# Kernel tail reworked: last expert scatter into its own four PSUM banks, with one residual add done on the tensor engine and the final norm re-split across engines

A Trainium2 kernel in raw Bass, reviewed for correctness before it was run.

## The reference

~~~python
import math
import jax, jax.numpy as jnp
from jax import lax
import numpy as np
D_MODEL = 1024
BATCH = 1
SEQ = 256
DEPTH = 2
N_A_LAYERS = (DEPTH + 1) // 2
N_B_LAYERS = DEPTH // 2
N_DENSE = (DEPTH + 1) // 2
N_MOE = DEPTH // 2
MLA_HEADS = 8
QK_NOPE = 128
QK_ROPE = 64
V_HEAD = 128
Q_LORA = 384
KV_LORA = 256
ROPE_THETA = 10000.0
Q_BLOCK = 128
SWA_HEADS = 16
SWA_KV_HEADS = 2
SWA_HEAD_DIM = 64
WINDOW = 128
BLOCK = 128
REL_BUCKETS = 32
REL_MAX_DIST = 128
D_FF = 2816
N_EXPERTS = 8
TOP_K = 2
D_FF_EXPERT = 3584
EPS = 1e-6
NEG_INF = -1e30
kernel_name = "yoco_mla_swa_sink_t5_moe_trunk"
def rmsnorm(x, g):
    xf = x.astype(jnp.float32)
    y = xf * lax.rsqrt(jnp.mean(xf * xf, axis=-1, keepdims=True) + EPS)
    return (y * g.astype(jnp.float32)).astype(x.dtype)
def rope(x, positions):
    half = x.shape[-1] // 2
    inv = ROPE_THETA ** (-jnp.arange(half, dtype=jnp.float32) / half)
    ang = positions.astype(jnp.float32)[..., None] * inv
    if x.ndim == 4:
        ang = ang[:, :, None, :]
    cos, sin = jnp.cos(ang), jnp.sin(ang)
    xf = x.astype(jnp.float32)
    x1, x2 = xf[..., :half], xf[..., half:]
    return jnp.concatenate([x1 * cos - x2 * sin, x2 * cos + x1 * sin], axis=-1).astype(x.dtype)
def t5_bucket(dist):
    n = jnp.maximum(dist, 0)
    max_exact = REL_BUCKETS // 2
    nf = jnp.maximum(n, 1).astype(jnp.float32)
    large = max_exact + (jnp.log(nf / max_exact) / math.log(REL_MAX_DIST / max_exact)
                         * (REL_BUCKETS - max_exact)).astype(jnp.int32)
    large = jnp.minimum(large, REL_BUCKETS - 1)
    return jnp.where(n < max_exact, n, large)
def mla(xn, positions, w_in, g_q, g_kv, w_uq, w_ukv, w_o):
    B, S, _ = xn.shape
    lat = xn @ w_in
    c_q = rmsnorm(lat[..., :Q_LORA], g_q)
    c_kv = rmsnorm(lat[..., Q_LORA:Q_LORA + KV_LORA], g_kv)
    k_rope = rope(lat[..., Q_LORA + KV_LORA:], positions)
    q = (c_q @ w_uq).reshape(B, S, MLA_HEADS, QK_NOPE + QK_ROPE)
    q_nope = q[..., :QK_NOPE]
    q_rope = rope(q[..., QK_NOPE:], positions)
    kv = (c_kv @ w_ukv).reshape(B, S, MLA_HEADS, QK_NOPE + V_HEAD)
    k_nope, v = kv[..., :QK_NOPE], kv[..., QK_NOPE:]
    scale = (QK_NOPE + QK_ROPE) ** -0.5
    nb = S // Q_BLOCK
    k_idx = jnp.arange(S)
    def to_blocks(t):
        return jnp.moveaxis(t.reshape(B, nb, Q_BLOCK, *t.shape[2:]), 1, 0)
    def block(args):
        qn, qr, i = args
        s = (jnp.einsum('bqhd,bkhd->bhqk', qn, k_nope, preferred_element_type=jnp.float32)
             + jnp.einsum('bqhr,bkr->bhqk', qr, k_rope, preferred_element_type=jnp.float32)) * scale
        q_idx = i * Q_BLOCK + jnp.arange(Q_BLOCK)
        s = jnp.where(k_idx[None, :] <= q_idx[:, None], s, NEG_INF)
        p = jax.nn.softmax(s, axis=-1).astype(v.dtype)
        return jnp.einsum('bhqk,bkhd->bqhd', p, v)
    o = lax.map(block, (to_blocks(q_nope), to_blocks(q_rope), jnp.arange(nb)))
    o = jnp.moveaxis(o, 0, 1).reshape(B, S, MLA_HEADS * V_HEAD)
    return o @ w_o
def shared_band_kv(h, positions, kv_g, kv_w, kv_b):
    B, S, _ = h.shape
    nb = S // BLOCK
    kv = rmsnorm(h, kv_g) @ kv_w + kv_b
    kvw = SWA_KV_HEADS * SWA_HEAD_DIM
    k = kv[..., :kvw].reshape(B, S, SWA_KV_HEADS, SWA_HEAD_DIM)
    v = kv[..., kvw:].reshape(B, S, SWA_KV_HEADS, SWA_HEAD_DIM)
    def band(t):
        pad = jnp.zeros((B, BLOCK) + t.shape[2:], t.dtype)
        tb = jnp.concatenate([pad, t], axis=1).reshape(B, nb + 1, BLOCK, *t.shape[2:])
        tb = jnp.concatenate([tb[:, :-1], tb[:, 1:]], axis=2)
        return jnp.moveaxis(tb, 1, 0)
    return band(k), band(v), band(positions)
def swa_sink(xn, positions, k_band, v_band, pos_band, rel_bias, w_q, b_q, sinks, w_o, b_o):
    B, S, _ = xn.shape
    nb = S // BLOCK
    G = SWA_HEADS // SWA_KV_HEADS
    scale = SWA_HEAD_DIM ** -0.5
    q = (xn @ w_q + b_q).reshape(B, nb, BLOCK, SWA_KV_HEADS, G, SWA_HEAD_DIM)
    q = jnp.moveaxis(q, 1, 0)
    qpos = jnp.moveaxis(positions.reshape(B, nb, BLOCK), 1, 0)
    off = jnp.arange(2 * BLOCK) - BLOCK
    rel_idx = jnp.arange(BLOCK)[:, None] - off[None, :]
    struct_ok = (rel_idx >= 0) & (rel_idx < WINDOW)
    sink = sinks.astype(jnp.float32).reshape(SWA_KV_HEADS, G)
    bias_tab = rel_bias.astype(jnp.float32).reshape(REL_BUCKETS, SWA_KV_HEADS, G)
    def block(args):
        qb, kb, vb, qp, kp, i = args
        s = jnp.einsum('bqhgd,bkhd->bhgqk', qb, kb, preferred_element_type=jnp.float32) * scale
        bucket = t5_bucket(qp[:, :, None] - kp[:, None, :])
        s = s + jnp.transpose(bias_tab[bucket], (0, 3, 4, 1, 2))
        valid = struct_ok & ((i * BLOCK + off) >= 0)[None, :]
        s = jnp.where(valid, s, NEG_INF)
        sink_col = jnp.broadcast_to(sink[None, :, :, None, None], s.shape[:-1] + (1,))
        p = jax.nn.softmax(jnp.concatenate([s, sink_col], axis=-1), axis=-1)[..., :-1]
        return jnp.einsum('bhgqk,bkhd->bqhgd', p.astype(vb.dtype), vb)
    o = lax.map(block, (q, k_band, v_band, qpos, pos_band, jnp.arange(nb)))
    o = jnp.moveaxis(o, 0, 1).reshape(B, S, SWA_HEADS * SWA_HEAD_DIM)
    return o @ w_o + b_o
def swiglu(xn, w_gate, w_up, w_down):
    return (jax.nn.silu(xn @ w_gate) * (xn @ w_up)) @ w_down
def moe(xn, w_router, w_gate, w_up, w_down):
    logits = (xn @ w_router).astype(jnp.float32)
    top_val, top_idx = lax.top_k(logits, TOP_K)
    top_w = jax.nn.softmax(top_val, axis=-1)
    gates = jnp.sum(jax.nn.one_hot(top_idx, N_EXPERTS, dtype=jnp.float32) * top_w[..., None], axis=-2)
    def per_seq(args):
        xs, gs = args
        hg = jnp.einsum('sd,edf->sef', xs, w_gate)
        hu = jnp.einsum('sd,edf->sef', xs, w_up)
        hh = jax.nn.silu(hg) * hu * gs[..., None].astype(xs.dtype)
        return jnp.einsum('sef,efd->sd', hh, w_down)
    return lax.map(per_seq, (xn, gates))
def setup_inputs(seed: int = 0) -> dict:
    key = jax.random.key(seed)
    ks = iter(jax.random.split(key, 40))
    f32 = jnp.float32
    def w(shape, fan_in):
        return jax.random.normal(next(ks), shape, f32) * (fan_in ** -0.5)
    def gain(shape):
        return 1.0 + 0.1 * jax.random.normal(next(ks), shape, f32)
    def small(shape, s=0.02):
        return s * jax.random.normal(next(ks), shape, f32)
    x = jax.random.normal(next(ks), (BATCH, SEQ, D_MODEL), f32)
    offset = jax.random.randint(next(ks), (BATCH, 1), 0, 1024, dtype=jnp.int32)
    positions = (offset + jnp.arange(SEQ, dtype=jnp.int32)[None, :]).astype(jnp.int32)
    kvw = SWA_KV_HEADS * SWA_HEAD_DIM
    return {
        "x": x,
        "positions": positions,
        "mla_w_in": w((N_A_LAYERS, D_MODEL, Q_LORA + KV_LORA + QK_ROPE), D_MODEL),
        "mla_g_q": gain((N_A_LAYERS, Q_LORA)),
        "mla_g_kv": gain((N_A_LAYERS, KV_LORA)),
        "mla_w_uq": w((N_A_LAYERS, Q_LORA, MLA_HEADS * (QK_NOPE + QK_ROPE)), Q_LORA),
        "mla_w_ukv": w((N_A_LAYERS, KV_LORA, MLA_HEADS * (QK_NOPE + V_HEAD)), KV_LORA),
        "mla_w_o": w((N_A_LAYERS, MLA_HEADS * V_HEAD, D_MODEL), MLA_HEADS * V_HEAD),
        "kv_g": gain((D_MODEL,)),
        "kv_w": w((D_MODEL, 2 * kvw), D_MODEL),
        "kv_b": small((2 * kvw,)),
        "swa_w_q": w((N_B_LAYERS, D_MODEL, SWA_HEADS * SWA_HEAD_DIM), D_MODEL),
        "swa_b_q": small((N_B_LAYERS, SWA_HEADS * SWA_HEAD_DIM)),
        "swa_sinks": small((N_B_LAYERS, SWA_HEADS), 0.5),
        "swa_w_o": w((N_B_LAYERS, SWA_HEADS * SWA_HEAD_DIM, D_MODEL), SWA_HEADS * SWA_HEAD_DIM),
        "swa_b_o": small((N_B_LAYERS, D_MODEL)),
        "rel_bias": small((REL_BUCKETS, SWA_HEADS), 0.5),
        "g_attn": gain((DEPTH, D_MODEL)),
        "g_ffn": gain((DEPTH, D_MODEL)),
        "ffn_w_gate": w((N_DENSE, D_MODEL, D_FF), D_MODEL),
        "ffn_w_up": w((N_DENSE, D_MODEL, D_FF), D_MODEL),
        "ffn_w_down": w((N_DENSE, D_FF, D_MODEL), D_FF),
        "moe_w_router": w((N_MOE, D_MODEL, N_EXPERTS), D_MODEL),
        "moe_w_gate": w((N_MOE, N_EXPERTS, D_MODEL, D_FF_EXPERT), D_MODEL),
        "moe_w_up": w((N_MOE, N_EXPERTS, D_MODEL, D_FF_EXPERT), D_MODEL),
        "moe_w_down": w((N_MOE, N_EXPERTS, D_FF_EXPERT, D_MODEL), D_FF_EXPERT),
        "g_final": gain((D_MODEL,)),
    }
def reference(x, positions, mla_w_in, mla_g_q, mla_g_kv, mla_w_uq, mla_w_ukv, mla_w_o,
              kv_g, kv_w, kv_b, swa_w_q, swa_b_q, swa_sinks, swa_w_o, swa_b_o, rel_bias,
              g_attn, g_ffn, ffn_w_gate, ffn_w_up, ffn_w_down,
              moe_w_router, moe_w_gate, moe_w_up, moe_w_down, g_final):
    h = x
    k_band = v_band = pos_band = None
    for l in range(DEPTH):
        xn = rmsnorm(h, g_attn[l])
        if l < N_A_LAYERS:
            a = l
            h = h + mla(xn, positions, mla_w_in[a], mla_g_q[a], mla_g_kv[a],
                        mla_w_uq[a], mla_w_ukv[a], mla_w_o[a])
        else:
            b = l - N_A_LAYERS
            if b == 0:
                k_band, v_band, pos_band = shared_band_kv(h, positions, kv_g, kv_w, kv_b)
            h = h + swa_sink(xn, positions, k_band, v_band, pos_band, rel_bias,
                             swa_w_q[b], swa_b_q[b], swa_sinks[b], swa_w_o[b], swa_b_o[b])
        xn = rmsnorm(h, g_ffn[l])
        if l % 2 == 0:
            j = l // 2
            h = h + swiglu(xn, ffn_w_gate[j], ffn_w_up[j], ffn_w_down[j])
        else:
            j = l // 2
            h = h + moe(xn, moe_w_router[j], moe_w_gate[j], moe_w_up[j], moe_w_down[j])
    return rmsnorm(h, g_final)
_drawn_inputs = setup_inputs
def setup_inputs(seed=0):
    import zlib
    import numpy as np
    out = dict(_drawn_inputs(seed))
    spreads = {}
    factors = {'swa_b_q': 5.837, 'swa_sinks': 7.107}
    for name, (base, spread) in spreads.items():
        noise = np.random.default_rng([zlib.crc32(name.encode()), seed]).standard_normal(out[name].shape)
        drawn = base * np.exp(spread * noise) if base else spread * noise
        out[name] = __import__('jax').numpy.asarray(drawn.astype(out[name].dtype))
    for name, factor in factors.items():
        out[name] = (out[name] * factor).astype(out[name].dtype)
    return out
~~~

## The kernel before

This version passed the check below.

Parts that the change does not touch are left out, as marked.

~~~python
from contextlib import ExitStack
import numpy as np
import concourse.bass as bass
from concourse import mybir
ALU = mybir.AluOpType
ACT = mybir.ActivationFunctionType
AX = mybir.AxisListType
F32 = mybir.dt.float32
F32R = mybir.dt.float32r
BF16 = mybir.dt.bfloat16
I32 = mybir.dt.int32
U32 = mybir.dt.uint32
P = 128
D = 1024
KD = D // P
S = 256
TT = S // P
EPS = 1e-6
NEG = -1e30
MH, NOPE, ROPE, VH = 8, 128, 64, 128
HALF = ROPE // 2
QL, KVL = 384, 256
MLA_SCALE = float((NOPE + ROPE) ** -0.5)
AH, KVH, HD = 16, 2, 64
G = AH // KVH
SWA_SCALE = float(HD ** -0.5)
WINDOW = 128
BUCKETS = 32
DFF = 2816
FC = 512
FCH = (DFF + FC - 1) // FC
NE, DFE = 8, 3584
HALF_F = DFE // 2
CH = HALF_F // 4
TILES = HALF_F // P
Q = 32
SLOTS = 96
NARROW = 64
REST = SLOTS - NARROW
SWEEPS = -(-S // SLOTS)
ITEMS_MAX = NE * SWEEPS
LASTQ = 256
RANK_AT = (0, 2, 7, 3, 6, 4, 5, 1)
RING = 7
SLOT = 4096
PIECE = DFE
LAPS = RING * SLOT // PIECE
FIRST_AT = 6
THIRDS = SLOTS // Q
LOOP_HEAD_AT = 144
C_ID, C_TRI, C_ONE, C_MLA, C_WIN, C_IOTA = 0, 128, 256, 384, 768, 1024
C_E8 = C_IOTA + SLOTS
C_THR = C_E8 + NE
C_INV = C_THR + 1
C_KEY = C_INV + HALF
C_RANK = C_KEY + NE
C_NEXT = C_RANK + NE
C_N = C_NEXT + SLOTS
V_GA0, V_GA1, V_GF0, V_GF1, V_KVG, V_GQ, V_GKV, V_KVB, V_BQ = 0, 8, 16, 24, 32, 40, 43, 45, 46
V_N = V_BQ + G
MAGIC = 1.5 * 2.0 ** 23
TWO_PI = 2 * np.pi
# ... lines 63 to 65 left out
PI_LO = float(np.nextafter(np.float32(np.pi), np.float32(0)))
def constants():
# ... lines 68 to 82 left out
    c[:, C_THR] = np.tile(np.array(thr, np.float32), P // BUCKETS)
# ... lines 84 to 230 left out
def build(nc, x, positions, w_in, g_q, g_kv, w_uq, w_ukv, w_o, kv_g, kv_w, kv_b, swa_w_q, swa_b_q,
          swa_sinks, swa_w_o, swa_b_o, rel_bias, g_attn, g_ffn, f_gate, f_up, f_down, w_router,
          e_gate, e_up, e_down, g_final, consts, out):
    with ExitStack() as ctx:
        at = {}
        def sb(name, shape, dt=F32):
            t = ctx.enter_context(nc.sbuf_tensor(name, shape, dt))
# ... lines 238 to 241 left out
        ps = ctx.enter_context(nc.psum_tensor("ps", [P, 8, 512], F32))
        s = Semaphores(lambda name: ctx.enter_context(nc.semaphore(name)))
# ... lines 244 to 282 left out
        MLA_DEAD = used[0]
# ... lines 284 to 293 left out
        QK_BANK = (2, 3, 6, 7, 6, 7, 6, 7)
# ... lines 295 to 304 left out
        fhhT_lo = over("fhhT_lo", [P, 6, S], "arena", 6 * S)
        xT_hi = over("xT_hi", [P, KD, S], "xT", 0)
        xT_lo = over("xT_lo", [P, KD, S], "xT2", 0)
        w_hi = over("w_hi", [P, 2, SLOT // 2], "ring", 5 * SLOT)
        w_lo = over("w_lo", [P, 2, SLOT // 2], "ring", 6 * SLOT)
        fhh = carve(2 * FC, "p (a n) -> p a n", a=2)
        fsg = carve(2 * FC, "p (a n) -> p a n", a=2)
        BIAS0 = used[0]
        assert BIAS0 + AH * P == MLA_DEAD
        bias0 = carve(AH * P, "p (k n) -> p k n", k=AH)
        bias1 = carve(AH * S, "p (k n) -> p k n", k=AH)
        onehot = sb("onehot", [P, 2, 3, P], BF16)
        assert used[0] <= 12288
        posq_i = sb("posq_i", [P, S], I32)
        posq = sb("posq", [P, S])
        posk_i = sb("posk_i", [P, 96], I32)
        posk = sb("posk", [P, 96])
        tabs_h = sb("tabs_h", [P, 2, 64])
        tabs = sb("tabs", [P, 64])
        tab_parts = sb("tab_parts", [P, 3, 64], BF16)
        used[0] = 0
        SCATTER_BANK = (6, 7, 6, 7)
        SWO_BANK = (5, 3, 4, 7)
        HT_BANK = (0, 1, 6, 0)
        GATHER_BANK, DOWN_BANK = 4, 6
        Q_BANK = (0, 5, 5, 5)
        SCORE_BANK, SOUT_BANK = (2, 3, 4, 7), 6
        def head_at(n):
            return 4 * (n // 4) + (0, 2, 1, 3)[n % 4]
        sqT = carve(G * S, "p (k n) -> p k n", k=G)
        skT = carve(S)
        sv = carve(TT * P, "p (t n) -> p t n", t=TT)
        spT = carve(4 * 3 * P, "p (k n) -> p k n", k=4)
        assert used[0] <= BIAS0
        used[0] = BIAS0 + AH * 3 * P
        sstat = carve(8 * 2 * AH, "p (a b n) -> p a b n", a=8, b=2)
        soT = xT2
        bo_row = xn[:, 0, :]
        used[0] = 0
        sel = carve(TT * SLOTS, "p (t n) -> p t n", t=TT)
        selg = carve(TT * SLOTS, "p (t n) -> p t n", t=TT)
        sgt = carve(TT * P, "p (t n) -> p t n", t=TT)
        xgT = carve(KD * SLOTS, "p (k n) -> p k n", k=KD)
        at_ysb = used[0]
        ysb = carve(D)
# ... lines 350 to 361 left out
        AHEAD_B = {KD - 2: arena[:, at_ysb:at_ysb + PIECE]}
        AHEAD_C = {LAPS + 5: early_row[:]}
        AHEAD_A = {LAPS + 6: arena[:, early:early + PIECE], LAPS + 7: arena[:, early + PIECE:early + 2 * PIECE]}
        AHEAD = {**AHEAD_A, **AHEAD_B, **AHEAD_C}
        OUTSIDE = len(AHEAD)
        BIAS_ROUNDS = S // 8
# ... lines 368 to 391 left out
        NU = len(units)
# ... lines 393 to 430 left out
        DENSE = len(stream)
# ... lines 432 to 453 left out
        NP = len(pieces)
# ... lines 455 to 513 left out
        def _(sp):
            sp.dma_start(h[:, 0, :], x[0, 0:P, :]).then_inc(s.x_loaded0, 16)
            sp.dma_start(ident, consts[:, C_ID:C_ID + P]).then_inc(s.ident_loaded, 16)
            sp.dma_start(h[:, 1, :], x[0, P:2 * P, :]).then_inc(s.x_loaded1, 16)
            for n, (name, src, k, cols, _, _) in enumerate(stream):
# ... lines 519 to 567 left out
                        sp.dma_start(piece(m, first), piece_of_expert(m, expert)).then_inc(landing(m, first), 16)
                    else:
                        src, mid = piece_of_expert(m, expert), PIECE // 2
                        sp.dma_start(piece(m, first)[:, 0:mid], src[:, 0:mid]).then_inc(landing(m, first), 16)
                        sp.dma_start(piece(m, first)[:, mid:PIECE], src[:, mid:PIECE]).then_inc(s.tail_landed, 16)
            load_item(0, 0, True)
            sp.wait_ge(s.counts_ready, 1)
            sp.wait_ge(s.order_ready, 1)
            with sp.Fori(1, NE) as i:
                load_item(i, sp.value_load(order[0:1, bass.ds(i, 1)], min_val=0, max_val=NE - 1), False)
            items = sp.value_load(n_items[0:1, 0:1], min_val=NE, max_val=ITEMS_MAX)
            for sweep in range(1, SWEEPS):
                with sp.If(items > sweep * NE):
                    with sp.Fori(0, NE) as e:
                        load_item(e + sweep * NE, sp.value_load(order[0:1, bass.ds(e, 1)], min_val=0, max_val=NE - 1), False)
                with sp.Else():
                    sp.nop()
            rows = out[0].rearrange("(t p) d -> t p d", p=P)
            sp.wait_ge(s.row_done, 1)
            sp.dma_start(rows[0], xn[:, 0, :]).then_inc(s.out_stored, 16)
            sp.wait_ge(s.row_done, 2)
            sp.dma_start(rows[1][:, 0:512], xn[:, 1, 0:512]).then_inc(s.out_stored, 16)
            sp.wait_ge(s.out_stored, 48)
        @block.gpsimd
        def _(pool):
            more = [
                (posq_i[:], positions[0:1, :].to_broadcast([P, S])),
                (kvb_row[:], kv_b[P:2 * P].rearrange("(a n) -> a n", a=1)),
                (wr[:, 0:KD, :], w_router[0].rearrange("(k p) e -> p k e", p=P)),
                (sinks_h[:], swa_sinks[0:1, :].to_broadcast([P, AH])),
            ]
            for kk in range(4):
                more.append((posk_i[32 * kk:32 * kk + 32, 0:64], positions[0:1, 64 * kk:64 * kk + 64].to_broadcast([32, 64])))
                more.append((posk_i[32 * kk:32 * kk + 32, 64:96], positions[0:1, 32 * kk:32 * kk + 32].to_broadcast([32, 32])))
            done = [0]
            def rstd(dst, src, n=1):
                done[0] += 1
                pool.wait_ge(s.ms_ready, done[0])
                nc.gpsimd.tensor_tensor(stat[:, dst:dst + n], stat[:, src:src + n], minus_half[:, 0:n], ALU.pow).then_inc(s.rstd_ready, 1)
            def rstd_rows():
                for t in range(TT):
                    rstd(4 + t, 2 + t)
            def rstd_of_halves(n, t):
                pool.wait_ge(s.half_squares, 4 * n + 2 * t + 1)
                nc.gpsimd.tensor_scalar(stat[:, 10 + t:11 + t], stat[:, 6 + t:7 + t], EPS, None, ALU.add).then_inc(s.eps_added, 1)
                rstd(4 + t, 2 + t)
            nc.gpsimd.memset(minus_half[:], -0.5).then_inc(s.pool_chain, 1)
# ... lines 615 to 631 left out
            for n in range(2):
                for t in range(TT):
                    rstd_of_halves(n, t)
            pool.wait_ge(s.sv_mm, 2)
            pool.dma_start(bo_row, swa_b_o[0:1, :].to_broadcast([P, D])).then_inc(s.rel_loaded, 16)
            pool.wait_ge(s.rel_loaded, 16 * 9)
            pool.wait_ge(s.xn_ready, 6)
            pool.wait_ge(s.xn_ready_a, 4)
            for t in range(TT):
                nc.gpsimd.tensor_tensor(h[:, t, :], h[:, t, :], bo_row, ALU.add).then_inc(s.bo_added, 1)
            pool.wait_ge(s.swo_mm, 2)
            for v in (slots[:, :, ITEMS_MAX:ITEMS_MAX + 1], ):
                nc.gpsimd.memset(v, -1.0).then_inc(s.cleared, 1)
            for v in (gates[:, :, ITEMS_MAX:ITEMS_MAX + 1], sgt[:]):
                nc.gpsimd.memset(v, 0.0).then_inc(s.cleared, 1)
            rstd_rows()
            pool.wait_ge(s.gu_read, KD - 1 + 6)
            pool.dma_start(gfin, g_final.rearrange("(a n) -> a n", a=1).to_broadcast([P, D])).then_inc(s.rel_loaded, 16)
            rstd_of_halves(2, 0)
            rstd_of_halves(2, 1)
        @block.scalar
        def _(act):
            def squares(t):
                act.activation(xn[:, t, :], h[:, t, :], ACT.Square, accum_out=stat[:, t:t + 1]).then_inc(s.ssq_ready, 1)
            loads = [
                (vecs[V_GA0:V_GA0 + 16, :], g_attn.rearrange("a (k n) -> (a k) n", n=P)),
                (vecs[V_GF0:V_GF0 + 16, :], g_ffn.rearrange("a (k n) -> (a k) n", n=P)),
                (vecs[V_KVG:V_KVG + 8, :], kv_g.rearrange("(k n) -> k n", n=P)),
                (vecs[V_GQ:V_GQ + 3, :], g_q[0].rearrange("(k n) -> k n", n=P)),
                (vecs[V_GKV:V_GKV + 2, :], g_kv[0].rearrange("(k n) -> k n", n=P)),
                (vecs[V_KVB:V_KVB + 1, :], kv_b[0:P].rearrange("(k n) -> k n", n=P)),
                (vecs[V_BQ:V_BQ + G, 0:HD], swa_b_q[0, 0:512].rearrange("(k n) -> k n", n=HD)),
                (vecs[V_BQ:V_BQ + G, HD:P], swa_b_q[0, 512:1024].rearrange("(k n) -> k n", n=HD)),
            ]
            for dst, src in loads:
                act.dma_start(dst, src).then_inc(s.smalls_loaded, 16)
            act.dma_start(pos_i[:], positions[0].rearrange("(t p) -> p t", p=P), allow_slow_non_contiguous=True).then_inc(s.pos_loaded, 16)
            def square_half(t, half, done, count, junk):
                act.wait_ge(done, count)
                act.activation(junk, h[:, t, half * 512:(half + 1) * 512], ACT.Square, scale=D ** -0.5,
                               accum_out=stat[:, 6 + 2 * half + t:7 + 2 * half + t]).then_inc(s.half_squares, 1)
            def mean_of_halves(n, t):
                act.wait_ge(s.half_squares, 4 * n + 2 * t + 2)
                act.wait_ge(s.eps_added, 2 * n + t + 1)
                act.activation(stat[:, 2 + t:3 + t], stat[:, 8 + t:9 + t], ACT.Identity, bias=stat[:, 10 + t:11 + t]).then_inc(s.ms_ready, 1)
            def scale_upper(n, t):
                act.wait_ge(s.rstd_ready, 5 + 2 * n + t)
                act.activation(xn[:, t, 512:D], h[:, t, 512:D], ACT.Copy, scale=stat[:, 4 + t:5 + t]).then_inc(s.xn_ready_a, 1)
            act.wait_ge(s.x_loaded0, 16)
            squares(0)
# ... lines 682 to 688 left out
            for t in range(TT):
                act.wait_ge(s.latq_mm, t + 1)
                act.activation(cq[:, t, :], ps[:, 4 + t, 0:QL], ACT.Square, accum_out=stat[:, t:t + 1]).then_inc(s.ssq_ready, 1)
            for t in range(TT):
                act.wait_ge(s.latkv_mm, t + 1)
                act.activation(ckv[:, t, :], ps[:, 6 + t, 0:KVL], ACT.Square, accum_out=stat[:, 6 + t:7 + t]).then_inc(s.ssq_ready, 1)
            def wo_hi_part(n):
                half, k = n // 2, 4 * (n % 2)
# ... lines 697 to 700 left out
            for u in range(8):
                if u == 2:
                    act.wait_ge(s.cT_mm, 2)
                    for k in range(2):
                        act.activation(ckvT[:, k, :], ps[:, 0, k * S:(k + 1) * S], ACT.Copy, scale=gcol(V_GKV, k)).then_inc(s.ckvT_ready, 1)
                    act.wait_ge(s.cT_mm, 3)
                    act.copy(krT, ps[:, 1, 0:S]).then_inc(s.krT_ready, 1)
# ... lines 708 to 717 left out
            for i in range(MH + 1):
                if i < MH:
                    act.wait_ge(s.negmax_ready, 2 * i + 2)
                    st = mstat[:, i, :]
                    act.activation(probs[:, i, 0:P], probs[:, i, 0:P], ACT.Exp, scale=MLA_SCALE, bias=st[:, 2:3],
                                   accum_out=st[:, 4:5]).then_inc(s.exp_ready, 1)
                    act.activation(probs[:, i, P:3 * P], probs[:, i, P:3 * P], ACT.Exp, scale=MLA_SCALE, bias=st[:, 3:4],
                                   accum_out=st[:, 5:6]).then_inc(s.exp_ready, 1)
                if i >= 1:
                    act.wait_ge(s.pT_mm, i)
# ... lines 728 to 779 left out
            def sexp(i):
# ... lines 781 to 783 left out
                act.activation(bias0[:, i, :], bias0[:, i, :], ACT.Exp, bias=sstat[:, 1, 0, i:i + 1],
                               accum_out=sstat[:, 4, 0, i:i + 1]).then_inc(s.sexp_ready, 1)
                act.activation(bias1[:, i, :], bias1[:, i, :], ACT.Exp, bias=sstat[:, 1, 1, i:i + 1],
                               accum_out=sstat[:, 4, 1, i:i + 1]).then_inc(s.sexp_ready, 1)
            def spT_evac(n):
                act.wait_ge(s.spT_mm, n + 1)
# ... lines 790 to 827 left out
            for t in range(TT):
                act.wait_ge(s.h_attn1, 2 * t + 2)
                act.activation(xn[:, t, :], h[:, t, :], ACT.Square, accum_out=stat[:, t:t + 1]).then_inc(s.ssq_ready, 1)
                act.wait_ge(s.ssq_ready, 7 + t)
                act.copy(xn[:, t, :], h[:, t, :]).then_inc(s.xn_ready, 1)
            act.wait_ge(s.gate_arg, 1)
            act.activation(rt[:, :, 49:50], rt[:, :, 48:49], ACT.Exp).then_inc(s.gate_exp, 1)
# ... lines 835 to 852 left out
            def act_item(i, narrow):
                n = 2 if narrow else THIRDS
                act.activation(stat[0:1, 12:13], cst[0:1, C_ONE:C_ONE + 1], ACT.Silu)
                for a in range(2):
                    for j in range(n):
                        silu_part(i, a, j, n)
                act.wait_ge(s.sgt_mm, i + 2)
                act.copy(sgt[0:SLOTS].rearrange("p t n -> p (t n)"), ps[0:SLOTS, 7, 0:S]).then_inc(s.sgt_ready, 1)
                act.wait_ge(s.gath_mm, i + 3)
                upper_xgT(1)
                act.wait_ge(s.down_mm, i * (2 * TILES) + (2 * TILES + 1))
                if narrow:
                    act.copy(ysb[0:NARROW, 0:512], ps[0:NARROW, DOWN_BANK, :]).then_inc(s.y_ready_a, 1)
                    return
                act.copy(ysb[NARROW:SLOTS, 512:1024], ps[SLOTS:P, DOWN_BANK, :]).then_inc(s.act_chain, 1)
                act.copy(ysb[0:SLOTS, 0:512], ps[0:SLOTS, DOWN_BANK, :]).then_inc(s.y_ready_a, 1)
            with act.Fori(0, items) as i:
                many = act.value_load(wide[0:1, bass.ds(i, 1)], min_val=0, max_val=1)
                with act.If(many > 0):
                    act_item(i, False)
                with act.Else():
                    act_item(i, True)
            for t in range(TT):
                for half in range(2):
                    square_half(t, half, s.h_final, 2 * t + half + 1, xT[:].rearrange("p k n -> p (k n)")[:, half * 512:(half + 1) * 512])
                mean_of_halves(2, t)
            orow = out[0].rearrange("(t p) d -> t p d", p=P)
            act.wait_ge(s.gained_last, 1)
            act.wait_ge(s.rstd_ready, 12)
            act.activation(xn[:, 1, 512:D], xn[:, 1, 512:D], ACT.Copy, scale=stat[:, 5:6]).then_inc(s.row_done_a, 1)
            act.wait_ge(s.row_done_a, 1)
            act.dma_start(orow[1][:, 512:D], xn[:, 1, 512:D]).then_inc(s.out_stored, 16)
        @block.tensor
        def _(pe):
            def rows_to_T(n, t, off):
                pe.wait_ge(s.xn_ready, 2 * n + t + 1)
                for k in range(KD):
                    if k == 4 and n >= 1:
                        pe.wait_ge(s.xn_ready_a, 2 * (n - 1) + t + 1)
                    mm = pe.transpose(ps[:, off + 2 * t + k // 4, (k % 4) * P:(k % 4 + 1) * P], xn[:, t, k * P:(k + 1) * P], ident)
                mm.then_inc(s.xT_mm, 1)
            pe.wait_ge(s.ident_loaded, 16)
            rows_to_T(0, 0, 0)
            pe.wait_ge(s.smalls_loaded, 16 * 8)
            pe.transpose(ps[:, 4, 0:V_N], vecs[:], ident[0:V_N, 0:V_N]).then_inc(s.vecT_mm, 1)
            rows_to_T(0, 1, 0)
            pe.wait_ge(s.vecT_ready, 1)
# ... lines 900 to 1035 left out
            wo_product(1, 1, range(KD))
            def ffn_passes(out, lhs, rhs_hi, rhs_lo, nk, first, last, t):
                c = slice(t * P, (t + 1) * P)
                for k in range(nk):
# ... lines 1040 to 1168 left out
            def sprobs_T(n):
# ... lines 1170 to 1174 left out
                pe.transpose(ps[:, n % 2, P:2 * P], bias1[:, i, 0:P], ident)
                pe.transpose(ps[:, n % 2, 2 * P:3 * P], bias1[:, i, P:2 * P], ident).then_inc(s.spT_mm, 1)
            def spv(p):
                pe.wait_ge(s.spT_ready, 2 * p + 2)
# ... lines 1179 to 1187 left out
            def quad_scores(q):
                sscores(4 * q)
                sscores(4 * q + 2)
            def swo_product(n, tiles, first, last):
                t, half = n // 2, n % 2
                w = w_of("swo%d" % half)
# ... lines 1194 to 1283 left out
            def gather(between=None):
# ... lines 1285 to 1292 left out
                mm.then_inc(s.gath_mm, 1)
            def wide_step(bank, slots, left, right, first, last):
                thirds = [slots[:, 32 * j:32 * j + 32] for j in range(3)]
                for j in range(3):
# ... lines 1297 to 1302 left out
            def products(i, kind, k, narrow, first_item):
# ... lines 1304 to 1306 left out
                piece_here(pe, i, m, first_item)
                if kind == "g" and k == 0:
                    pe.wait_ge(s.xgT_ready_v, i + 2)
                if kind == "g" and k == (4 if narrow else 0):
                    pe.wait_ge(s.xgT_ready_a, i + 2)
                first, last = k == 0, k == KD - 1
                for a in range(2):
                    for j in range(n):
                        if kind == "u" and first:
                            pe.wait_ge(s.sg_ready, i * (2 * THIRDS) + done_at(a, j, n))
                        lhs = xgT[:, k, Q * j:Q * j + Q]
                        for q in range(4):
                            c0 = (4 * a + q) * CH
                            mm = pe.matmul(ps[Q * q:Q * q + Q, bank_of(a, j), 0:CH], lhs, w[:, c0:c0 + CH], start=first, stop=last)
                        if last:
                            mm.then_inc(s.gate_mm if kind == "g" else s.up_mm, step_of(a, j, n))
                if not last:
                    mm.then_inc(s.gu_read, 1)
            def scatter(i, t, last=False, nothing=False):
                if t == 0:
                    pe.wait_ge(s.y_ready_a, i + 1)
                    pe.wait_ge(s.y_ready_v, i + 1)
                    pe.wait_ge(s.sgt_ready, i + 1)
                for half in range(2):
                    j = 2 * t + half
                    if t == 1 and last:
                        pe.wait_ge(s.h_final, half + 1)
                    elif t == 1:
                        pe.wait_ge(s.h_added, i * 4 + (half + 2))
                    pe.matmul(ps[:, SCATTER_BANK[j], :], sgt[0:SLOTS, t, :],
                              cst[0:SLOTS, 0:512] if nothing else ysb[0:SLOTS, half * 512:(half + 1) * 512],
                              start=True, stop=True).then_inc(s.scat_mm, 1)
            def scatter_T(i):
                pe.wait_ge(s.selg_ready, i * 2 + 3)
                pe.wait_ge(s.h_added, i * 4 + 5)
                pe.transpose(ps[0:SLOTS, 7, 0:P], selg[:, 0, :], ident)
                pe.transpose(ps[0:SLOTS, 7, P:2 * P], selg[:, 1, :], ident).then_inc(s.sgt_mm, 1)
            def down(i, half, j, narrow, first_item):
                r = half * TILES + j
                for m in down_pieces(r):
                    if r == 0 or m not in down_pieces(r - 1):
                        piece_here(pe, i, m, first_item)
                if in_tail(r) and not in_tail(r - 1):
                    pe.wait_ge(s.tail_landed, i * 16 + 16)
                if r == 0:
                    pe.wait_ge(s.sgt_ready, i + 2)
                if j == 0:
                    pe.wait_ge(s.hhT_ready, i * 2 + (half + 1))
# ... lines 1355 to 1385 left out
                    down(i, 0, j, narrow, first)
                pe.wait_ge(s.sel_ready, i * 2 + 5)
                pe.wait_ge(s.hhT_ready, i * 2 + 2)
                gather()
                for j in range(TILES):
                    down(i, 1, j, narrow, first)
            many = pe.value_load(wide[0:1, 0:1], min_val=0, max_val=1)
            with pe.If(many < 1):
                pe_item(0, True, True)
            with pe.Else():
                pe_item(0, False, True)
            with nc.Fori(1, items, engines=[mybir.EngineType.PE], hint_back_edge=True,
                         head_slot={mybir.EngineType.PE: LOOP_HEAD_AT}) as i:
                many = pe.value_load(wide[0:1, bass.ds(i, 1)], min_val=0, max_val=1)
                with pe.If(many < 1):
                    pe_item(i, True, False)
                with pe.Else():
                    pe_item(i, False, False)
            scatter(items, 0, True)
            scatter(items, 1, True)
        @block.vector
        def _(dve):
            chain = [0]
            def link(ins):
                chain[0] += 1
                ins.then_inc(s.dve_chain, 1)
                dve.wait_ge(s.dve_chain, chain[0])
            squares, norms = [0], [0]
            def mean_squares(dst, src, width, n=1, tiles=1):
                squares[0] += tiles
                norms[0] += 1
                dve.wait_ge(s.ssq_ready, squares[0])
                dve.tensor_scalar(stat[:, dst:dst + n], stat[:, src:src + n], 1.0 / width, EPS, ALU.mult, ALU.add).then_inc(s.ms_ready, 1)
            def norm_rows(t, gain=None):
                mean_squares(2 + t, t, D)
                dve.wait_ge(s.rstd_ready, norms[0])
                if gain is None:
                    dve.tensor_scalar(xn[:, t, :], h[:, t, :], stat[:, 4 + t:5 + t], None, ALU.mult).then_inc(s.xn_ready, 1)
                else:
                    dve.scalar_tensor_tensor(out=xn[:, t, :], in0=h[:, t, :], scalar=stat[:, 4 + t:5 + t], in1=gain,
                                             op0=ALU.mult, op1=ALU.mult).then_inc(s.xn_ready, 1)
            def scale_lower(t):
                norms[0] += 1
                dve.wait_ge(s.rstd_ready, norms[0])
                dve.tensor_scalar(xn[:, t, 0:512], h[:, t, 0:512], stat[:, 4 + t:5 + t], None, ALU.mult).then_inc(s.xn_ready, 1)
            def evac_xT(n, t, off, dst, gain):
                dve.wait_ge(s.xT_mm, 2 * n + t + 1)
# ... lines 1433 to 1461 left out
            mean_squares(8, 0, QL, 2, 2)
            dve.wait_ge(s.rstd_ready, 3)
            for t in range(TT):
                dve.tensor_scalar(cq[:, t, :], ps[:, 4 + t, 0:QL], stat[:, 12 + t:13 + t], None, ALU.mult).then_inc(s.cq_ready, 1)
            dve.wait_ge(s.cT_mm, 1)
            for k in range(3):
                dve.tensor_scalar(cqT[:, k, :], ps[:, k // 2, (k % 2) * S:(k % 2 + 1) * S], gcol(V_GQ, k), None, ALU.mult).then_inc(s.cqT_ready, 1)
            mean_squares(10, 6, KVL, 2, 2)
            dve.wait_ge(s.rstd_ready, 4)
            for t in range(TT):
                dve.tensor_scalar(ckv[:, t, :], ps[:, 6 + t, 0:KVL], stat[:, 14 + t:15 + t], None, ALU.mult).then_inc(s.ckv_ready, 1)
            dve.wait_ge(s.sincos_ready, 2)
            for t in range(TT):
# ... lines 1475 to 1491 left out
            for t in range(TT):
# ... lines 1493 to 1505 left out
                link(dve.tensor_tensor(b, x1, sin, ALU.mult))
                dve.tensor_tensor(o[:, :, HALF:ROPE], a, b, ALU.add).then_inc(s.qrope_ready, 1)
                dve.wait_ge(s.qrope_ready, 2 * t + 2)
            dve.wait_ge(s.qrT_mm, 1)
            for k in range(4):
                dve.tensor_copy(qrT[:, k, :], ps[:, 4 + k // 2, (k % 2) * S:(k % 2 + 1) * S]).then_inc(s.qrT_ready, 1)
            def mla_max(i):
                dve.wait_ge(s.score_mm, i + 1)
                st = mstat[:, i, :]
                dve.tensor_tensor(probs[:, i, :], ps[:, i % 4, 0:3 * P], cst[:, C_MLA:C_MLA + 3 * P], ALU.add).then_inc(s.s_ready, 1)
                dve.wait_ge(s.s_ready, i + 1)
                dve.tensor_reduce(st[:, 0:1], probs[:, i, 0:P], AX.X, ALU.max, negate=True)
# ... lines 1518 to 1551 left out
            def add_out(n, mm, done, bank=(0, 1, 2, 3)):
                t, half = n // 2, n % 2
                dve.wait_ge(mm, n + 1)
                hv = h[:, t, half * 512:(half + 1) * 512]
                dve.tensor_tensor(hv, hv, ps[:, bank[n], :], ALU.add).then_inc(done, 1)
            def w_lo_part(q):
                w, hi, lo = unit_of_weights(q)
# ... lines 1559 to 1592 left out
            def bias_out(r):
                dve.wait_ge(s.bias_mm, r + 1)
                for dst, c0, nj, m, n in ((bias1, 0, 2, C_WIN, S), (bias0, 128, 1, C_WIN + P, P)):
                    src = ps[:, 7, c0:c0 + nj * 64].rearrange("p (j k h) -> p j k h", j=nj, k=4)
                    mask = cst[:, m:m + n].rearrange("p (k j) -> p j k", k=4)[:, nj * r:nj * r + nj, :]
                    o = dst.rearrange("p h (k j) -> p j k h", k=4)[:, nj * r:nj * r + nj]
                    dve.tensor_tensor(o, src, mask.unsqueeze(3).to_broadcast([P, nj, 4, AH]), ALU.add).then_inc(s.bias_ready, 1)
            def ffn_hidden(c, t):
                n = f_cols(c)
# ... lines 1602 to 1613 left out
            def ffn_add(n):
# ... lines 1615 to 1618 left out
                if before:
                    dve.wait_ge(s.fh_added, before[-1] + 1)
                dve.tensor_tensor(hv, hv, ps[:, 5 + n % 2, :], ALU.add).then_inc(s.fh_added, 1)
            for q in range(1, NU):
                if q >= 2:
# ... lines 1624 to 1650 left out
            def swa_scores(q):
                for i in range(4 * q, 4 * q + 4):
                    dve.wait_ge(s.sscore_mm, i + 1)
                    b = SCORE_BANK[i % 4]
                    dve.scalar_tensor_tensor(out=bias0[:, i, :], in0=ps[:, b, 0:P], scalar=SWA_SCALE, in1=bias0[:, i, :],
                                             op0=ALU.mult, op1=ALU.add).then_inc(s.ss_ready, 1)
                    dve.scalar_tensor_tensor(out=bias1[:, i, :], in0=ps[:, b, P:3 * P], scalar=SWA_SCALE, in1=bias1[:, i, :],
                                             op0=ALU.mult, op1=ALU.add).then_inc(s.ss_ready, 1)
                c = slice(4 * q, 4 * q + 4)
                dve.wait_ge(s.ss_ready, 8 * q + 8)
# ... lines 1661 to 1685 left out
            def evac_hT(t, half):
                dve.wait_ge(s.hT_mm, 2 * t + half + 1)
                src = ps[:, HT_BANK[2 * t + half], :].rearrange("p (k n) -> p k n", k=4)
                dve.tensor_copy(xT[:, 4 * half:4 * half + 4, t * P:(t + 1) * P], src).then_inc(s.hT_ready, 1)
            add_out(0, s.swo_mm, s.h_attn1, SWO_BANK)
            add_out(1, s.swo_mm, s.h_attn1, SWO_BANK)
# ... lines 1692 to 1713 left out
            link(dve.tensor_tensor(o2, e8, idx[:, :, 1:2].to_broadcast([P, TT, NE]), ALU.is_equal))
            dve.tensor_tensor(mask, o1, o2, ALU.add).then_inc(s.route_mask, 1)
            link(dve.tensor_tensor(z[:, :, 0:1], top[:, :, 1:2], top[:, :, 0:1], ALU.subtract))
            dve.wait_ge(s.rstd_ready, norms[0])
            dve.tensor_tensor(z[:, :, 0:1], z[:, :, 0:1], stat[:, 4:6].unsqueeze(2), ALU.mult).then_inc(s.gate_arg, 1)
            dve.wait_ge(s.route_cum_mm, 1)
            cum = rt[:, :, 64:72]
            link(dve.scalar_tensor_tensor(out=cum, in0=ps[:, 1, 0:TT * NE].rearrange("p (t n) -> p t n", t=TT), scalar=1.0, in1=mask,
                                          op0=ALU.add, op1=ALU.mult))
            for t in range(TT):
                dve.tensor_scalar(sel[:, t, :], cst[:, C_NEXT:C_NEXT + SLOTS], cum[:, t, 0:1], stat[:, 4 + t:5 + t], ALU.is_equal, ALU.mult).then_inc(s.sel_ready, 1)
            dve.wait_ge(s.route_cum_mm, 2)
            counts = ps[:, 3, 0:8]
# ... lines 1727 to 1766 left out
            items = dve.value_load(n_items[0:1, 0:1], min_val=NE, max_val=ITEMS_MAX)
            def add_rows(i, j, done=s.h_added):
                t, half = j // 2, j % 2
                dve.wait_ge(s.scat_mm, i * 4 + (j + 2))
                hv = h[:, t, half * 512:(half + 1) * 512]
                dve.tensor_tensor(hv, hv, ps[:, SCATTER_BANK[j], :], ALU.add).then_inc(done, 1)
            def dve_item(i, narrow):
                n = 2 if narrow else THIRDS
# ... lines 1775 to 1780 left out
                for t in range(TT):
                    dve.tensor_scalar(sel[:, t, :], iota, slots[:, t, bass.ds(i + 1, 1)], stat[:, 4 + t:5 + t], ALU.is_equal, ALU.mult).then_inc(s.sel_ready, 1)
                def gated(a, j):
                    b = bank_of(a, j)
# ... lines 1785 to 1794 left out
                        gated(a, j)
                        turned(a, j - 1)
                    turned(a, n - 1)
                dve.wait_ge(s.gath_first, i + 3)
                dve.tensor_tensor(xgT[:, 0:4, :], ps[:, GATHER_BANK, 0:4 * SLOTS].rearrange("p (k n) -> p k n", k=4),
                                  vecT[:, V_GF1:V_GF1 + 4].unsqueeze(2).to_broadcast([P, 4, SLOTS]), ALU.mult).then_inc(s.xgT_ready_v, 1)
                dve.wait_ge(s.down_mm, i * (2 * TILES) + (2 * TILES + 1))
                if narrow:
                    dve.tensor_copy(ysb[0:NARROW, 512:1024], ps[64:64 + NARROW, DOWN_BANK + 1, :]).then_inc(s.y_ready_v, 1)
                else:
                    dve.tensor_copy(ysb[0:NARROW, 512:768], ps[0:NARROW, DOWN_BANK + 1, 0:LASTQ]).then_inc(s.y_last, 1)
                    dve.tensor_copy(ysb[0:NARROW, 768:1024], ps[64:64 + NARROW, DOWN_BANK + 1, 0:LASTQ]).then_inc(s.y_ready_v, 1)
            with dve.Fori(0, items) as i:
                many = dve.value_load(wide[0:1, bass.ds(i, 1)], min_val=0, max_val=1)
                with dve.If(many > 0):
                    dve_item(i, False)
                with dve.Else():
                    dve_item(i, True)
            for j in range(4):
                add_rows(items, j, s.h_final)
            dve.wait_ge(s.rel_loaded, 16 * 10)
            dve.wait_ge(s.h_final, 4)
            dve.tensor_tensor(xn[:, 1, 512:D], h[:, 1, 512:D], gfin[:, 512:D], ALU.mult).then_inc(s.gained_last, 1)
            for t, c in ((0, slice(0, D)), (1, slice(0, 512))):
                norms[0] += 1
                dve.wait_ge(s.rstd_ready, norms[0])
                dve.scalar_tensor_tensor(out=xn[:, t, c], in0=h[:, t, c], scalar=stat[:, 4 + t:5 + t], in1=gfin[:, c],
                                         op0=ALU.mult, op1=ALU.mult).then_inc(s.row_done, 1)
_INS = ["x", "positions", "mla_w_in", "mla_g_q", "mla_g_kv", "mla_w_uq", "mla_w_ukv", "mla_w_o", "kv_g", "kv_w", "kv_b",
        "swa_w_q", "swa_b_q", "swa_sinks", "swa_w_o", "swa_b_o", "rel_bias", "g_attn", "g_ffn", "ffn_w_gate", "ffn_w_up",
        "ffn_w_down", "moe_w_router", "moe_w_gate", "moe_w_up", "moe_w_down", "g_final"]
def kernel(**inputs):
    import concourse.bacc as bacc
    from concourse.bass_utils import run_bass_kernel_spmd
    nc = bacc.Bacc("TRN2", target_bir_lowering=False, num_devices=1)
    arrays, args = {}, []
    for name in _INS:
        a = np.ascontiguousarray(inputs[name])
        arrays["in_" + name] = a
        args.append(nc.dram_tensor("in_" + name, a.shape, mybir.dt.from_np(a.dtype), kind="ExternalInput").ap())
    arrays["consts"] = constants()
    args.append(nc.dram_tensor("consts", (P, C_N), F32, kind="ExternalInput").ap())
    args.append(nc.dram_tensor("out_0", (1, S, D), F32, kind="ExternalOutput").ap())
    build(nc, *args)
    r = run_bass_kernel_spmd(nc, [arrays], core_ids=[0])
    return r.results[0]["out_0"]
~~~

## The change

The change shortens the tail after the last expert item. The last four scatter products go to separate banks 0 to 3, so none waits for an earlier bank to be drained, and the residual of the last quarter is put into its bank early by an identity matmul. ScalarE then squares that quarter straight from PSUM while VectorE multiplies it by the final gain. The epsilon add moves from GpSimd to VectorE, and row 0 is scaled in two halves around it.

~~~diff
--- before.py
+++ after.py
@@ -323,8 +323,9 @@
         tabs = sb("tabs", [P, 64])
         tab_parts = sb("tab_parts", [P, 3, 64], BF16)
         used[0] = 0
         SCATTER_BANK = (6, 7, 6, 7)
+        LAST_BANK = (0, 1, 2, 3)
         SWO_BANK = (5, 3, 4, 7)
         HT_BANK = (0, 1, 6, 0)
         GATHER_BANK, DOWN_BANK = 4, 6
         Q_BANK = (0, 5, 5, 5)
@@ -582,11 +583,11 @@
                         load_item(e + sweep * NE, sp.value_load(order[0:1, bass.ds(e, 1)], min_val=0, max_val=NE - 1), False)
                 with sp.Else():
                     sp.nop()
             rows = out[0].rearrange("(t p) d -> t p d", p=P)
-            sp.wait_ge(s.row_done, 1)
+            sp.wait_ge(s.row_done, 2)
             sp.dma_start(rows[0], xn[:, 0, :]).then_inc(s.out_stored, 16)
-            sp.wait_ge(s.row_done, 2)
+            sp.wait_ge(s.row_done, 3)
             sp.dma_start(rows[1][:, 0:512], xn[:, 1, 0:512]).then_inc(s.out_stored, 16)
             sp.wait_ge(s.out_stored, 48)
         @block.gpsimd
         def _(pool):
@@ -646,10 +647,9 @@
                 nc.gpsimd.memset(v, 0.0).then_inc(s.cleared, 1)
             rstd_rows()
             pool.wait_ge(s.gu_read, KD - 1 + 6)
             pool.dma_start(gfin, g_final.rearrange("(a n) -> a n", a=1).to_broadcast([P, D])).then_inc(s.rel_loaded, 16)
-            rstd_of_halves(2, 0)
-            rstd_of_halves(2, 1)
+            rstd_rows()
         @block.scalar
         def _(act):
             def squares(t):
                 act.activation(xn[:, t, :], h[:, t, :], ACT.Square, accum_out=stat[:, t:t + 1]).then_inc(s.ssq_ready, 1)
@@ -871,12 +871,16 @@
                 with act.If(many > 0):
                     act_item(i, False)
                 with act.Else():
                     act_item(i, True)
-            for t in range(TT):
-                for half in range(2):
-                    square_half(t, half, s.h_final, 2 * t + half + 1, xT[:].rearrange("p k n -> p (k n)")[:, half * 512:(half + 1) * 512])
-                mean_of_halves(2, t)
+            junk = xT[:].rearrange("p k n -> p (k n)")[:, 0:512]
+            for j in range(3):
+                square_half(j // 2, j % 2, s.h_final, j + 1, junk)
+                if j == 1:
+                    mean_of_halves(2, 0)
+            act.wait_ge(s.scat_mm, items * 4 + 5)
+            act.activation(junk, ps[:, LAST_BANK[3], :], ACT.Square, scale=D ** -0.5, accum_out=stat[:, 9:10]).then_inc(s.half_squares, 1)
+            mean_of_halves(2, 1)
             orow = out[0].rearrange("(t p) d -> t p d", p=P)
             act.wait_ge(s.gained_last, 1)
             act.wait_ge(s.rstd_ready, 12)
             act.activation(xn[:, 1, 512:D], xn[:, 1, 512:D], ACT.Copy, scale=stat[:, 5:6]).then_inc(s.row_done_a, 1)
@@ -1321,18 +1325,16 @@
                         if last:
                             mm.then_inc(s.gate_mm if kind == "g" else s.up_mm, step_of(a, j, n))
                 if not last:
                     mm.then_inc(s.gu_read, 1)
-            def scatter(i, t, last=False, nothing=False):
+            def scatter(i, t, nothing=False):
                 if t == 0:
                     pe.wait_ge(s.y_ready_a, i + 1)
                     pe.wait_ge(s.y_ready_v, i + 1)
                     pe.wait_ge(s.sgt_ready, i + 1)
                 for half in range(2):
                     j = 2 * t + half
-                    if t == 1 and last:
-                        pe.wait_ge(s.h_final, half + 1)
-                    elif t == 1:
+                    if t == 1:
                         pe.wait_ge(s.h_added, i * 4 + (half + 2))
                     pe.matmul(ps[:, SCATTER_BANK[j], :], sgt[0:SLOTS, t, :],
                               cst[0:SLOTS, 0:512] if nothing else ysb[0:SLOTS, half * 512:(half + 1) * 512],
                               start=True, stop=True).then_inc(s.scat_mm, 1)
@@ -1400,10 +1402,17 @@
                 with pe.If(many < 1):
                     pe_item(i, True, False)
                 with pe.Else():
                     pe_item(i, False, False)
-            scatter(items, 0, True)
-            scatter(items, 1, True)
+            pe.wait_ge(s.h_added, items * 4 + 1)
+            pe.matmul(ps[:, LAST_BANK[3], :], ident, h[:, 1, 512:D], start=True, stop=False)
+            pe.wait_ge(s.y_ready_a, items + 1)
+            pe.wait_ge(s.y_ready_v, items + 1)
+            pe.wait_ge(s.sgt_ready, items + 1)
+            for j in range(4):
+                t, half = j // 2, j % 2
+                pe.matmul(ps[:, LAST_BANK[j], :], sgt[0:SLOTS, t, :], ysb[0:SLOTS, half * 512:(half + 1) * 512],
+                          start=(j < 3), stop=True).then_inc(s.scat_mm, 1)
         @block.vector
         def _(dve):
             chain = [0]
             def link(ins):
@@ -1809,18 +1818,30 @@
                 with dve.If(many > 0):
                     dve_item(i, False)
                 with dve.Else():
                     dve_item(i, True)
-            for j in range(4):
-                add_rows(items, j, s.h_final)
             dve.wait_ge(s.rel_loaded, 16 * 10)
-            dve.wait_ge(s.h_final, 4)
-            dve.tensor_tensor(xn[:, 1, 512:D], h[:, 1, 512:D], gfin[:, 512:D], ALU.mult).then_inc(s.gained_last, 1)
-            for t, c in ((0, slice(0, D)), (1, slice(0, 512))):
-                norms[0] += 1
-                dve.wait_ge(s.rstd_ready, norms[0])
+            def with_eps(t):
+                dve.wait_ge(s.half_squares, 8 + 2 * t + 1)
+                dve.tensor_scalar(stat[:, 10 + t:11 + t], stat[:, 6 + t:7 + t], EPS, None, ALU.add).then_inc(s.eps_added, 1)
+            def out_rows(t, c):
                 dve.scalar_tensor_tensor(out=xn[:, t, c], in0=h[:, t, c], scalar=stat[:, 4 + t:5 + t], in1=gfin[:, c],
                                          op0=ALU.mult, op1=ALU.mult).then_inc(s.row_done, 1)
+            for j in range(3):
+                t, half = j // 2, j % 2
+                dve.wait_ge(s.scat_mm, items * 4 + (j + 2))
+                hv = h[:, t, half * 512:(half + 1) * 512]
+                dve.tensor_tensor(hv, hv, ps[:, LAST_BANK[j], :], ALU.add).then_inc(s.h_final, 1)
+            with_eps(0)
+            dve.wait_ge(s.scat_mm, items * 4 + 5)
+            dve.tensor_tensor(xn[:, 1, 512:D], ps[:, LAST_BANK[3], :], gfin[:, 512:D], ALU.mult).then_inc(s.gained_last, 1)
+            dve.wait_ge(s.h_final, 3)
+            dve.wait_ge(s.rstd_ready, 11)
+            out_rows(0, slice(0, 512))
+            with_eps(1)
+            out_rows(0, slice(512, D))
+            dve.wait_ge(s.rstd_ready, 12)
+            out_rows(1, slice(0, 512))
 _INS = ["x", "positions", "mla_w_in", "mla_g_q", "mla_g_kv", "mla_w_uq", "mla_w_ukv", "mla_w_o", "kv_g", "kv_w", "kv_b",
         "swa_w_q", "swa_b_q", "swa_sinks", "swa_w_o", "swa_b_o", "rel_bias", "g_attn", "g_ffn", "ffn_w_gate", "ffn_w_up",
         "ffn_w_down", "moe_w_router", "moe_w_gate", "moe_w_up", "moe_w_down", "g_final"]
 def kernel(**inputs):
~~~

## The check

The check is the build for the chip, then a run in the instruction-level simulator with its race detector on. The run must end, and the outputs must be finite and agree with the reference within bounds. The ways it can end:

A. it passes
B. a data race: two accesses to the same memory (SBUF, PSUM or DRAM) that nothing orders, a PSUM bank conflict among them
C. a semaphore race: a wait that different increments can meet, or an increment or clear that is not ordered with a wait and can change what the wait sees
D. deadlock or hang: instructions wait on each other for ever, whether the build finds the cycle, the simulator stops, or the run times out
E. NaN or inf turns up in an output or on the way
F. wrong values: finite, but they differ from the reference by more than the check allows
G. a read of memory that was never written or still holds another tile's data, or an access out of bounds
H. the build refuses the kernel: no space, an operand or instruction that the hardware rules do not allow, or a check of the builder such as low-precision accumulation
I. the chip stops the program with an error

## The review, before the run

**Semaphore counts**
- `scat_mm`: the loop's waits `i * 4 + (j + 2)` imply a base of 1, so the loop ends at `items*4 + 1`. The four new matmuls reach `items*4 + 5`, which ScalarE and VectorE both await.
- `h_added` also has base 1. `pe.wait_ge(s.h_added, items * 4 + 1)` equals the last `scatter_T` wait, so it is reachable. It orders the identity matmul's read of `h[:, 1, 512:D]` after the last loop add.
- `h_final` now has three increments, and no wait exceeds 3.
- `half_squares` starts the tail at 8. The squares make it 9, 10, 11 and 12. `with_eps` waits for 9 and 11, and `mean_of_halves` for 10 and 12.
- `eps_added` goes from 4 to 5 and 6. GpSimd's four increments precede VectorE's through ScalarE's earlier waits and `half_squares`.
- `ms_ready` and `rstd_ready` reach 11 and 12 through `rstd_rows()`. `row_done` reaches 3, and `out_stored` reaches 48.

**Deadlock.** `with_eps(0)` needs only the first square. `mean_of_halves(2, 0)` needs `eps_added` 5, and the third square follows it. VectorE meanwhile waits for `rstd_ready` 11, which does not need the third square. There is no cycle.

**PSUM reuse.** Gate and up products appear to use banks 0 to 5. PE waits for `hhT_ready` at `i * 2 + 2` before its last gather, so those reads are finished. Gather uses 4 and apparently 5, and down uses 6 and 7. The identity matmul has `start=True` and covers 128 x 512 of bank 3. The fourth scatter has `start=False`, and no other group opens in that bank in between. The sum is h plus the expert output.

**SBUF.** `stat[:, 9:10]` is the right column for t=1, half=1. VectorE waits for `h_final` 3 before reading h back. `xn` is overwritten only after PE has passed the last gather. ScalarE's scaling of `xn[:, 1, 512:D]` waits for `gained_last`.

**Doubtful place 1: `junk`.** The old code gave each half its own scratch, `[:, half * 512:(half + 1) * 512]`. The scratch was reused for t=1 only after `mean_of_halves(2, 0)` had waited for both squares. Now every square writes `xT` columns 0:512.
- Square j=0 and square j=1 have only `act.wait_ge(s.h_final, 2)` between them. That increment comes from a VectorE add which does not depend on square j=0.
- Square j=2 follows the `half_squares` 10 wait, so it is ordered.
- The fourth square follows j=2 with only the `scat_mm` wait, and PE does not wait for square j=2.

So two pairs of ScalarE writes to the same bytes have nothing but program order between them. The passing code treats such pairs as needing a wait. After squaring into `xn[:, t, :]` it has `act.wait_ge(s.ssq_ready, 7 + t)` before `act.copy(xn[:, t, :], ...)`, and the shared output is the only hazard that wait can cover. The rope loop likewise waits for its own `qrope_ready` before reusing its temporaries.

**Doubtful place 2: bank 3.** At `scat_mm` `items*4 + 5`, ScalarE reads `ps[:, LAST_BANK[3], :]` for the square and VectorE reads it for `gained_last`. Nothing orders the two. The Trainium skill, "PSUM — Partial Sum Buffer", says two engines on one bank and quadrant collide even when both only read. A detector that follows data alone might ignore two reads, but one that checks banks would not.

**Numerics and shapes.** The identity matmul is fp32 on fp32. The square uses the same `D ** -0.5` scale as before. Shapes match: 128 x 512 everywhere. No value error was found.

The place that deserves the least trust is the shared `junk` output of consecutive squares, followed by the double read of bank 3.

A 0.26, B 0.65, C 0.02, D 0.02, E 0.005, F 0.02, G 0.01, H 0.01, I 0.005

Forecast: B

## The result

The version failed with a data race.

~~~text
RaceCondition: Single-core race (core 0)
WRITE(xT) without proper synchronization with prior op WRITE(xT) which is Activation instruction #320, but this WRITE is only synchronized with Activation instructions through #319.
Prior Instruction I-1431 : ACT Activation wait:S[h_final]>=1 out=[dt.float32@xT_set:[[2048, 128], [1, 512]], dt.float32@stat_set+6:[[16, 128], [1, 1]]] in=[dt.float32@h_set:[[2048, 128], [1, 512]], 0, 0.03125, 0] func=ActivationFunctionType.Square  update:S[half_squares]++1
Current Instruction I-1433 : ACT Activation wait:S[h_final]>=2 out=[dt.float32@xT_set:[[2048, 128], [1, 512]], dt.float32@stat_set+8:[[16, 128], [1, 1]]] in=[dt.float32@h_set+512:[[2048, 128], [1, 512]], 0, 0.03125, 0] func=ActivationFunctionType.Square  update:S[half_squares]++1
~~~

## The repair

A later version passed the same check. Against the failing version:

~~~diff
--- before.py
+++ after.py
@@ -866,25 +866,25 @@
                     return
                 act.copy(ysb[NARROW:SLOTS, 512:1024], ps[SLOTS:P, DOWN_BANK, :]).then_inc(s.act_chain, 1)
                 act.copy(ysb[0:SLOTS, 0:512], ps[0:SLOTS, DOWN_BANK, :]).then_inc(s.y_ready_a, 1)
             with act.Fori(0, items) as i:
                 many = act.value_load(wide[0:1, bass.ds(i, 1)], min_val=0, max_val=1)
                 with act.If(many > 0):
                     act_item(i, False)
                 with act.Else():
                     act_item(i, True)
-            junk = xT[:].rearrange("p k n -> p (k n)")[:, 0:512]
+            junk = xT[:].rearrange("p (j k) n -> p j (k n)", j=4)
             for j in range(3):
-                square_half(j // 2, j % 2, s.h_final, j + 1, junk)
+                square_half(j // 2, j % 2, s.h_final, j + 1, junk[:, j, :])
                 if j == 1:
                     mean_of_halves(2, 0)
-            act.wait_ge(s.scat_mm, items * 4 + 5)
-            act.activation(junk, ps[:, LAST_BANK[3], :], ACT.Square, scale=D ** -0.5, accum_out=stat[:, 9:10]).then_inc(s.half_squares, 1)
+            act.wait_ge(s.gained_last, 1)
+            act.activation(junk[:, 3, :], ps[:, LAST_BANK[3], :], ACT.Square, scale=D ** -0.5, accum_out=stat[:, 9:10]).then_inc(s.half_squares, 1)
             mean_of_halves(2, 1)
             orow = out[0].rearrange("(t p) d -> t p d", p=P)
             act.wait_ge(s.gained_last, 1)
             act.wait_ge(s.rstd_ready, 12)
             act.activation(xn[:, 1, 512:D], xn[:, 1, 512:D], ACT.Copy, scale=stat[:, 5:6]).then_inc(s.row_done_a, 1)
             act.wait_ge(s.row_done_a, 1)
             act.dma_start(orow[1][:, 512:D], xn[:, 1, 512:D]).then_inc(s.out_stored, 16)
         @block.tensor
         def _(pe):
~~~

## Why

**The fault.** The new tail defines one scratch for every ScalarE square: `junk = xT[:].rearrange("p k n -> p (k n)")[:, 0:512]`. The loop `for j in range(3):` passes that same slice each time. Squares j=0 and j=1 therefore both write columns 0 to 511 of `xT`. The message shows this: both outputs are `xT_set:[[2048, 128], [1, 512]]` with no offset. The accumulator outputs do not clash, since `6 + 2 * half + t` gives columns 6 and 8, the `stat_set+6` and `stat_set+8` of the message.

**The order of events.**
1. VectorE's add j=0 raises `h_final` to 1. ScalarE issues square j=0, which is I-1431 with `wait:S[h_final]>=1`.
2. VectorE's add j=1 raises `h_final` to 2. That add waited for `scat_mm` at `items * 4 + 3`. The tail matmuls behind `scat_mm` wait for no square, so add j=1 proves nothing about square j=0.
3. ScalarE issues square j=1, which is I-1433 with `wait:S[h_final]>=2`, and writes the same bytes.

The first wait on `half_squares` at 10 is in `mean_of_halves(2, 0)`, after square j=1. So at I-1433 ScalarE has observed completion of its own work only through #319, while the earlier writer is #320. The detector does not accept program order on ScalarE as an ordering of two writes.

The passing version wrote the two halves to separate slices, `[:, half * 512:(half + 1) * 512]`. It came back to a slice for t=1 only after `mean_of_halves` had waited for both squares of t=0.

**A second pair of the same kind.** Square j=2 is safe against the first two, because it follows the wait for `half_squares` 10. The fourth square writes `junk` again after `act.wait_ge(s.scat_mm, items * 4 + 5)`. That wait does not depend on square j=2. The run stopped at the first pair, so no message for this one is shown.

**The repair.** `junk = xT[:].rearrange("p (j k) n -> p j (k n)", j=4)` cuts the 2048 columns into four slices of 512. `junk[:, j, :]` gives squares 0 to 2 the columns 0–511, 512–1023 and 1024–1535. `junk[:, 3, :]` gives the fourth square 1536–2047. No two squares share an output byte, so both pairs are cured by construction, not hidden.

**The changed wait.** `act.wait_ge(s.gained_last, 1)` in place of the `scat_mm` wait has nothing to do with the reported message. It makes ScalarE's read of `ps[:, LAST_BANK[3], :]` follow VectorE's read of the same bank. VectorE reaches that multiply only after `scat_mm` at `items * 4 + 5`, so ScalarE's dependence on the last matmul is kept. The wait could not replace the fourth slice: the work before `gained_last` includes `with_eps(0)`, which waits only for `half_squares` 9, the first square. It says nothing about square j=2. The later, unchanged `act.wait_ge(s.gained_last, 1)` is now already met when reached.

**Not settled.** The repair changes the slices and the wait together. Whether the slices alone would pass, or whether the detector would object to the two unordered reads of bank 3, is not shown by any run above.

## On a chip

The reported write-after-write should do no harm to the output: the printed tail never reads `junk` back, and each sum goes to its own `stat` column, so only the checker objects; this rests on the code. The unordered ScalarE and VectorE reads of bank 3 in the same version are another matter: by the Trainium skill's "PSUM — Partial Sum Buffer" page, two engines reading one bank and quadrant at once raise a collision error and can return wrong data. No run above shows that collision.

## The review in hindsight

The review forecast B and named the pair that the tool reported. The deciding step was in doubtful place 1: squares j=0 and j=1 "have only `act.wait_ge(s.h_final, 2)` between them", and that increment "comes from a VectorE add which does not depend on square j=0". The step followed the semaphore back to its producer and asked what that producer had itself waited for.

It then settled whether same-engine program order would be accepted by looking at the passing code, where `act.wait_ge(s.ssq_ready, 7 + t)` stands between two ScalarE writes of `xn[:, t, :]`. The message confirms that reading.

The fourth square against j=2 and the double read of bank 3 were also named. The repair changes both places, though the failing run got far enough to report neither. No real flaw in the review bears on the result.

## What to carry to other kernels

When a change merges ScalarE or VectorE scratch outputs that used to be separate, list every write to the merged bytes and find the wait or explicit drain between each two, even where all are on one engine and nobody reads the result. A wait counts if the increment it needs comes from the earlier write itself or from work that waited for that write; a semaphore raised by another engine's work that is independent of that write does not order the two writes. Where spare space exists, a slice per instruction removes the overlap between those writes without adding a wait, but check that earlier reads and writes of the spare space are themselves ordered before it. When two engines are given the same PSUM bank to read, order those reads as well, since the skill's PSUM page counts read against read as a collision.
